# A change to a kernel

A Trainium2 kernel in raw Bass. Each change is traced through the code before it is run; then its result is given, and at the end why.

## The inputs

From the reference program:

~~~python
D_MODEL = 1024
BATCH = 1
SEQ = 256
DEPTH = 2
N_A_LAYERS = DEPTH // 2
N_B_LAYERS = DEPTH - N_A_LAYERS
CHUNK = 128
A_EXPAND = 2
A_WIDTH = A_EXPAND * D_MODEL
A_GROUPS = 16
A_GROUP_DIM = A_WIDTH // A_GROUPS
HEAD_DIM = 64
N_Q_HEADS = D_MODEL // HEAD_DIM
N_KV_HEADS = max(1, N_Q_HEADS // 8)
Q_PER_KV = N_Q_HEADS // N_KV_HEADS
B_WIDTH = N_Q_HEADS * HEAD_DIM
KV_WIDTH = N_KV_HEADS * HEAD_DIM
WINDOW = 128
ROPE_THETA = 10000.0
EPS = 1e-5
DEPTH_2 = 1
N_HEADS_NA = 8
N_HEADS_DIL = 8
D_NA = N_HEADS_NA * HEAD_DIM
D_DIL = N_HEADS_DIL * HEAD_DIM
D_MIX = D_NA + D_DIL
GRID_W = 64
NA_ROWS_MAX = 8
NA_COLS = 16
DIL_CONFIGS = ((128, 1), (512, 4), (2048, 16))
Q_BLOCK = 128
PEER_HEADS = 8
PEER_NKEYS = 128
PEER_N = PEER_NKEYS * PEER_NKEYS
PEER_DKEY = 256
PEER_TOPK = 16
PEER_TOKEN_BLOCK = 128
EPS_2 = 1e-6
_drawn_inputs = setup_inputs
def setup_inputs(seed=0):
    out = dict(first_inputs(seed))
    for name, value in second_inputs(seed + 1).items():
        if name != "x":
            out[name + "_2"] = value
    return out
def setup_inputs(seed=0):
    import zlib
    import numpy as np
    out = dict(_drawn_inputs(seed))
    spreads = {}
    factors = {'a_norm_g': 2.884,
     'a_ln_g': 7.664,
     'a_ln_b': 7.675,
     'a_bs': 3.901,
     'kv_norm_g': 5.844,
     'b_kv': 2.689,
     'b_norm_g': 5.599,
     'b_bq': 6.683,
     'b_sinks': 2.951,
     'norm1_g_2': 3.843,
     'na_rpb_2': 2.723,
     'out_norm_na_g_2': 60.495,
     'out_norm_dil_g_2': 57.524,
     'final_g_2': 22.632,
     'norm2_g_2': 15.012}
    for name, (base, spread) in spreads.items():
        noise = np.random.default_rng([zlib.crc32(name.encode()), seed]).standard_normal(out[name].shape)
        drawn = base * np.exp(spread * noise) if base else spread * noise
        out[name] = __import__('jax').numpy.asarray(drawn.astype(out[name].dtype))
    for name, factor in factors.items():
        out[name] = (out[name] * factor).astype(out[name].dtype)
    return out
~~~

## The kernel

This version passes the check below. Parts that the changes do not touch are left out, as marked.

~~~python
from contextlib import ExitStack
import numpy as np
import concourse.bass as bass
from concourse import mybir
F32 = mybir.dt.float32
F32R = mybir.dt.float32r
F16 = mybir.dt.float16
U32 = mybir.dt.uint32
I32 = mybir.dt.int32
ALU = mybir.AluOpType
ACT = mybir.ActivationFunctionType
AX_X = mybir.AxisListType.X
P = 128
T = 256
NT = T // P
# ... lines 16 to 20 left out
HD = 64
NPAIR = 8
NMOD = 6 * D // P
NK = 128
PH = 8
TOPK = 16
# ... lines 27 to 38 left out
C_WQ = C_COUT + KC
TOP = 24
OWN = 64
TD = T - OWN
ROUNDS = TD // 8
HOT = TOP + ROUNDS
EARLY = NK - 2
C_U = C_WQ + 2 * PH
# ... lines 47 to 49 left out
V_ROW = (C_U + EARLY) * P
assert C_WQ % RING == 2 and (C_U + EARLY) % RING == 0 and LATE % 4 == 0
# ... lines 52 to 56 left out
ROWS = [TOPK // (a + 1) for a in range(TOPK)]
STARTS = [sum(ROWS[:a]) for a in range(TOPK)]
NCAND = sum(ROWS)
GATE_SCALE = 2.0 ** 15
GROUPS = OWN // 4
# ... lines 62 to 73 left out
class Chain:
    def __init__(self, eng, sem):
        self.eng, self.sem, self.n = eng, sem, 0
    def mark(self, ins):
        self.n += 1
        ins.then_inc(self.sem, 1)
        return self.n
    def after(self, n):
        self.eng.wait_ge(self.sem, n)
    def __call__(self, ins):
        self.after(self.mark(ins))
# ... lines 85 to 97 left out
def two_block_kernel(nc, stream, xT, vecs, cI, cB, rows, wsT, adaT, att_bias, skT, spill, out):
    with ExitStack() as ctx:
        def sb(name, shape, dt=F32):
            return ctx.enter_context(nc.sbuf_tensor(name, shape, dt))
        def sem(name):
            return ctx.enter_context(nc.semaphore(name))
# ... lines 104 to 109 left out
        ident, iota = idio[:, 0:P], idio[:, P:2 * P]
# ... lines 111 to 120 left out
        base_hot = nc.lookup_mloc(tmp[3]).addr
        O1 = nc.alloc_sbuf_tensor_at("O1", [P, 8, NK], F32, offset=base_hot)
        O2a = nc.alloc_sbuf_tensor_at("O2a", [P, 4, NK], F16, offset=base_hot + 8 * NK * 4)
        gate_w = nc.alloc_sbuf_tensor_at("gate_w", [P, T], F32, offset=base_hot + 10 * NK * 4)
        O2b = nc.alloc_sbuf_tensor_at("O2b", [P, 2, 4, NK], F16, offset=base_hot + 12 * NK * 4)
        gate_h = gate_w[:, :].bitcast(F16).rearrange("p (t x) -> p t x", x=2)
# ... lines 127 to 132 stand in the diff
        ident_h = own_list("ident_h", 0, [P, P], F16)
        own_i1 = own_list("own_i1", 1, [P, P], F16)
        own_gate = own_list("own_gate", 2, [P, OWN])
        own_row = own_list("own_row", 3, [P, OWN], I32)
# ... lines 137 to 142 stand in the diff
        def at(name, kib, shape, dt=F32):
            off = int(kib * 1024)
            assert off + int(np.prod(shape[1:])) * 4 <= T * NK * 4, name
            return nc.alloc_sbuf_tensor_at(name, shape, dt, offset=base + off)
# ... lines 147 to 184 left out
        on = at("on", 95, [P, NT, P])
# ... lines 186 to 193 left out
        below = at("below", TOP, [P, NT * PH, TOPK, NCAND], I32)
        qt = at("qt", 68, [P, 2, T])
        sc = at("sc", 70, [P, 2, NT, NK])
        v16 = at("v16", 72, [P, NT, 2 * PH, TOPK])
        i16 = at("i16", 74, [P, NT, 2 * PH, TOPK], U32)
        cand = at("cand", 76, [P, NT * PH, NCAND])
        cid = at("cid", 79.5, [P, NT * PH, NCAND])
        best = at("best", 83, [P, NT * PH, TOPK])
# ... lines 202 to 214 stand in the diff
        fgr = at("fgr", 12, [P, D])
        yo = at("yo", 16, [P, NT, D])
        unread = at("unread", 32, [P, NT, D])
# ... lines 218 to 226 left out
        small_rc = small[:, 144:152].rearrange("p (a k) -> p a k", a=2)
        mv = small[:, 152:156]
        rstd, st0, st1 = small[:, 156:158], small[:, 158:160], small[:, 160:162]
# ... lines 230 to 239 stand in the diff
        vec_in, c_in, a_in, b_in, sk_in = sem("vec_in"), sem("c_in"), sem("a_in"), sem("b_in"), sem("sk_in")
        x_in = [sem(f"x_in{i}") for i in range(2)]
        first_in = [sem(f"first_in{i}") for i in range(2)]
# ... lines 243 to 248 left out
            sem("sum_ready"), sem("psn_ready"), sem("m_ready"), sem("root_ready"), sem("r_ready"))
        rt_ready, rtok_ready, add_ready = sem("rt_ready"), sem("rtok_ready"), sem("add_ready")
# ... lines 251 to 257 stand in the diff
        own_gated, own_turned, own_w_ready = sem("own_gated"), sem("own_turned"), sem("own_w_ready")
        fetch_in = [sem(f"fetch_in{i}") for i in range(3)]
# ... lines 260 to 282 left out
        lists_ready, lt_mm, lt_ready, exp_in, exp_ready = (
            sem("lists_ready"), sem("lt_mm"), sem("lt_ready"), sem("exp_in"), sem("exp_ready"))
# ... lines 285 to 301 left out
        def _(sp):
# ... lines 303 to 313 left out
            def half_tiles(i):
                pair, half = i % 4, slice(i // 4 * 512, i // 4 * 512 + 512)
                return stream[C_COUT + 2 * pair:C_COUT + 2 * pair + 2].rearrange("a p n -> p a n")[:, :, half]
            def place(c):
                if C_U + EARLY <= c < C_D:
                    return c + EARLY
                if C_D <= c < C_D + EARLY:
# ... lines 321 to 327 left out
            def row(lo, n):
# ... lines 329 to 336 left out
            sp.dma_start(cb[:, :], row(0, D)).then_inc(c_in, 16)
# ... lines 338 to 344 left out
            for k, loads in enumerate(later):
                for j in range(RING):
                    load(RING * (k + 1) + j)
                    if j == 1:
                        for dst, src, done in loads:
                            sp.dma_start(dst, src).then_inc(done, 16)
# ... lines 351 to 408 left out
        def _(act):
# ... lines 410 to 412 left out
            def load_ada(n, g=None):
                act.wait_ge(ada_used, up(n - 1, g, 2))
                src = adaT[n:n + 1].rearrange("a p n -> p a n") if g is None else ada_pairs[n % 2][:, bass.ds(g + n // 2, 1), :]
                act.dma_start(ada[:, n % 2:n % 2 + 1, :], src).then_inc(ada_in[n % 2], 16)
            def load_bias(m, g=None):
                act.wait_ge(s_ready, up(8 + m - 1, g, 2))
                src = att_bias[m:m + 1].rearrange("a p n -> p a n") if g is None else bias_pairs[m % 2][:, bass.ds(g + m // 2, 1), :]
                act.dma_start(bias[:, m % 2:m % 2 + 1, :], src).then_inc(bias_in[m % 2], 16)
            def hi(c, g=None):
# ... lines 422 to 425 left out
                act.activation(WH[:, slot, :], raw[:, slot, :], ACT.Copy).then_inc(h_done, 1)
# ... lines 427 to 435 left out
            for half, came, done in ((slice(0, CW // 2), first_in, half_high), (slice(CW // 2, CW), raw_in, h_done)):
                for c in range(2):
                    act.wait_ge(came[c], 16)
                    act.activation(WH[:, c, half], raw[:, c, half], ACT.Copy).then_inc(done, 1)
# ... lines 440 to 450 left out
            def v_step(q):
                act.wait_ge(chunk_done, 2 * q + 2)
                for t in range(NT):
                    act.activation(V[:, t, q * T:(q + 1) * T], ps[:, q % 2 * 2 + t, 0:T], ACT.Copy).then_inc(v_out, 1)
# ... lines 455 to 469 left out
            def y_high(n, g=None):
                act.wait_ge(yf_ready, up(n + 1, g, 2))
                act.activation(tiles(YH, n, g, 2), tmp[4 + n % 2][:, :].unsqueeze(1), ACT.Copy).then_inc(yh_ready, 1)
# ... lines 473 to 489 left out
            def sq_gained(n, g=None):
                act.wait_ge(x_ready, up(8 + n + 1, g, 4))
                act.wait_ge(sacc_done, up(8 + 2 * n - 1, g, 8))
                act.activation(tmp[4][:, :].unsqueeze(1), tiles(x, n, g, 4), ACT.Square).then_inc(sq_ready, 1)
# ... lines 494 to 496 left out
            def sq_tile(k, src, ready, value, n, g, per):
# ... lines 498 to 500 left out
                act.activation(tmp[4][:, :].unsqueeze(1), tiles(src, n, g, per), ACT.Square).then_inc(sq_ready, 1)
            def aout_after(n, g=None):
                for i, XH in enumerate((X1H, X2H)):
                    act.wait_ge(xg_ready, up(2 * n + i + 1, g, 4))
                    act.activation(tiles(XH, n, g, 2), tmp[2 * i + n % 2][:, :].unsqueeze(1),
                                   ACT.Copy).then_inc(xh_ready, 1)
# ... lines 507 to 525 left out
            act.activation(R[:, 1, :], ps[:, 7, T:2 * T], ACT.Copy).then_inc(spread_out, 1)
# ... lines 527 to 542 left out
            def pt_out(p, g, blocks):
# ... lines 544 to 546 left out
                for h in range(2):
                    act.activation(pT[:, h, 0:blocks, :].rearrange("p k t -> p (k t)"), ps[:, 6 + h, 0:blocks * P],
                                   ACT.Copy).then_inc(pt_ready, 1)
            def swa_step(m, g=None):
                if m < 8:
                    hi(C_QG + 3 + 2 * m, g)
                    if g is None and m == 2:
                        act.wait_ge(vt_mm, 1)
                        act.activation(vB[:, :, :].rearrange("p t d -> p (t d)"), ps[:, 2, T:2 * T],
                                       ACT.Copy).then_inc(v_ready, 1)
# ... lines 557 to 560 left out
                if g is not None or m >= 3:
                    act.wait_ge(yf_ready, up(AG + m - 2, g, 2))
                    act.activation(tiles(YH, m - 2, g, 2), tmp[4 + (m + 1) % 2][:, :].unsqueeze(1),
                                   ACT.Copy).then_inc(yh_ready, 1)
# ... lines 565 to 587 left out
            def gained_high(n):
                act.wait_ge(xg_ready, 2 * KC + n + 1)
                act.activation(XGH[:, n, 0:T], tmp[n % 2][:, :], ACT.Copy).then_inc(xh_ready, 1)
# ... lines 591 to 605 left out
            def vf_out(n, bank):
                act.wait_ge(chunk_done, v2_chunk(n) + 1)
                act.activation(vF[:, n, :], ps[:, bank, 0:T + 2], ACT.Copy).then_inc(vf_ready, 1)
# ... lines 609 to 639 left out
            def mix_step(m, g=None):
                if m < 8:
# ... lines 642 to 644 left out
                    act.activation(qs[:, m % 2, :], ps[:, m % 2, 0:T], ACT.Copy).then_inc(qt_ready, 1)
# ... lines 646 to 676 left out
            def norm_high(n):
                act.wait_ge(yf_ready, AG + 8 + n + 1)
                act.activation(YH[:, 1 + n, :], gained_out[n], ACT.Copy).then_inc(yh_ready, 1)
            steps(act, mix_step, 8)
            exps(15, None, False)
            for h, turned in enumerate(((pt_first, 1), (pt_mm, 16))):
# ... lines 683 to 685 left out
                act.activation(pT[:, h, 0:4, :].rearrange("p k t -> p (k t)"), ps[:, 6 + h, 0:4 * P],
                               ACT.Copy).then_inc(pt_ready, 1)
# ... lines 688 to 713 left out
            def xtok_out(i, turned):
                act.wait_ge(tr_mm, turned)
                link.mark(act.activation(xtok[:, i // 2, i % 2 * 512:i % 2 * 512 + 512], ps[:, xtok_bank(i), :], ACT.Copy))
# ... lines 717 to 725 left out
            def qt_out(n, g=None):
# ... lines 727 to 729 left out
                act.activation(qt[:, n % 2, :], ps[:, n % 2, 0:T], ACT.Copy).then_inc(qt_ready, 1)
            def sc_out(n, g=None):
# ... lines 732 to 734 left out
                act.activation(sc[:, n % 2, :, :].rearrange("p t n -> p (t n)"), ps[:, 2 + n % 2, 0:T],
                               ACT.Copy).then_inc(sc_ready, 1)
# ... lines 737 to 744 left out
            for i in range(2):
                link.mark(act.activation(g2b[:, i * 512:i * 512 + 512], ps[:, (6, 3)[i], :], ACT.Copy))
# ... lines 747 to 756 left out
            def early_gelu(j, g=None):
                act.wait_ge(chunk_done, up(C_U + j + 1, g, 4))
                act.activation(tiles(A, j, g, 4), ps[:, j % 2:j % 2 + 1, 0:T], ACT.Gelu).then_inc(gelu_ready, 1)
            def early_step(j, g=None):
                hi(C_U + 3 + j, g)
                early_gelu(j, g)
                if g is None and j == 0:
                    sc_out(2 * PH - 1)
# ... lines 765 to 782 stand in the diff
            def hot_second(e):
                o = O2b[:, e % 2, :, :].rearrange("p k n -> p (k n)")
# ... lines 785 to 788 left out
            def gates_out(e):
                act.wait_ge(gate_mm, 2 * e + 2)
                src = ps[:, gate_bank(e):gate_bank(e) + 2, :].rearrange("p b (t n) -> p (b t) n", t=4)
                act.activation(A[:, in_place(e):NK, 8 * e:8 * e + 8].rearrange("p j t -> p t j"),
                               src[:, :, in_place(e):NK], ACT.Copy, scale=1.0 / GATE_SCALE).then_inc(gate_out, 1)
            def gelu_round(m):
                j, n = TOP + m, 8 * (m + 1)
                act.wait_ge(chunk_done, C_U + j + 1)
                act.activation(ps[:, j % 2, 0:n], ps[:, j % 2, 0:n], ACT.Gelu)
# ... lines 798 to 804 stand in the diff
                    hot_second(e + 1)
                gates_out(e)
# ... lines 807 to 809 left out
            def w_high(j):
                if j >= 2 and j < NK - 1:
                    act.wait_ge(chunk_done, C_D + j - 1)
                act.activation(wv_of(j)[:, :, 0], A[:, j, 0:TD], ACT.Copy).then_inc(wh_ready, 1)
            w_high(0)
            w_high(1)
            def up_step(i, g=None):
                tm = tmp[i % 2]
                act.wait_ge(chunk_done, up(C_U + HOT + i + 1, g, 4))
                if g is not None or i >= 2:
                    act.wait_ge(w_ready, up(i - 1, g, 4))
                act.activation(tm[:, :], ps[:, i % 2, T:2 * T], ACT.Copy).then_inc(half_ready, 1)
                hi(C_U + HOT + 3 + i, g)
                act.wait_ge(pre_ready, up(i + 1, g, 4))
                act.activation(tiles(A, HOT + i, g, 4)[:, :, TD:T], tm[:, TD:T].unsqueeze(1), ACT.Gelu)
                act.activation(tm[:, 0:TD], tm[:, 0:TD], ACT.Gelu).then_inc(gelu_ready, 1)
            fours(act, LATE, up_step)
            def own_weights():
                act.wait_ge(own_turned, 1)
                for half in range(2):
                    rows_ = slice(half * OWN, (half + 1) * OWN)
                    act.activation(own_w[rows_, :], ps[rows_, 0, half * OWN:(half + 1) * OWN],
                                   ACT.Copy).then_inc(own_w_ready, 1)
            def own_compare(q):
                o = own_hot[:, 0, :, :].rearrange("p t e -> p (t e)")
                act.wait_ge(own_spread, q + 1)
                if q == 0:
                    act.wait_ge(own_part_ready, 2)
                else:
                    act.wait_ge(own_mm, q - 1)
# ... lines 840 to 845 stand in the diff
                    hi(C_D + 3 + j)
                if 0 <= j - FIRST_PICK < PICKS:
# ... lines 848 to 865 left out
                if j == NK - 4:
                    act.wait_ge(own_added, OWN)
                    act.activation(own_sum[:, :], ps[:, 2:4, :].rearrange("p b n -> p (b n)"),
                                   ACT.Copy).then_inc(own_sum_ready, 1)
            act.wait_ge(token_done, 1)
            act.activation(half_sum[:, 0:512], ps[:, 6, :], ACT.Copy).then_inc(half_sum_ready, 1)
            act.activation(small[:, 167:168], vec[:, 0:1], ACT.Sqrt, scale=0.0).then_inc(act_link, 1)
            def last_square(k, src, dst, ready):
                act.wait_ge(fy_ready, ready)
                act.activation(dst, src, ACT.Square, scale=D ** -0.5, accum_out=fsum[:, k:k + 1]).then_inc(fsum_ready, 1)
# ... lines 876 to 885 left out
            act.activation(yo[:, 1, :], sqf[:, 1, :], ACT.Copy, scale=rstd[:, 0:1]).then_inc(first_out, 1)
# ... lines 887 to 889 left out
        def _(dve):
# ... lines 891 to 911 left out
            def token_root(m):
                dve.wait_ge(root_ready, m)
                link(dve.reciprocal(rstd, st1))
# ... lines 915 to 920 left out
            for half, high, done in ((slice(0, CW // 2), half_high, half_low), (slice(CW // 2, CW), h_done, l_done)):
# ... lines 922 to 981 left out
            def sv_bias(n, g=None):
                dve.wait_ge(sv_mm, up(n + 1, g, 2))
                dve.tensor_tensor(tmp[2 + n % 2][:, :].rearrange("p (c t) -> p c t", c=NT),
                                  ps[:, 4 + n % 2, 0:T].rearrange("p (c t) -> p c t", c=NT),
                                  tiles(bsb, n, g, 2).broadcast_to([P, NT, P]), ALU.add).then_inc(svb_ready, 1)
# ... lines 987 to 1071 left out
            def soft_in(p, g, sinks, between=None):
# ... lines 1073 to 1087 left out
                if not sinks:
                    dve.tensor_reduce(negm, s[:, :, :], AX_X, ALU.min).then_inc(negm_ready, 1)
                    return
                dve.tensor_reduce(negm_h[:, :, 1], s_h[:, :, P:3 * P], AX_X, ALU.min).then_inc(mx_ready, 1)
                dve.tensor_reduce(negm_h[:, :, 0], s_h[:, :, 0:P], AX_X, ALU.min).then_inc(near_ready, 1)
# ... lines 1093 to 1098 left out
                dve.tensor_tensor(dsk.unsqueeze(1), negm.unsqueeze(1), tiles(sinkb, p, g, 2), ALU.add).then_inc(dsk_ready, 1)
            def soft_sum(p, g, sinks):
# ... lines 1101 to 1107 left out
                dve.reciprocal(small_rc[:, par, :], small_den[:, par, :]).then_inc(rc_ready, 1)
# ... lines 1109 to 1321 left out
            dve.tensor_tensor(diags[:, :, :], ident.unsqueeze(1).broadcast_to([P, KC, P]),
                              mod[:, 40:48].unsqueeze(2).broadcast_to([P, KC, P]), ALU.mult).then_inc(diag_ready, 1)
# ... lines 1324 to 1339 left out
            def top16(rows, firsts, bests, places, taken):
                a = [link.mark(dve.max(b[:, 0:8], row)) for row, b in zip(rows, bests)]
                for row, b, place, first in zip(rows, bests, places, a):
                    link.after(first)
                    link.mark(dve.max_index(place[:, 0:8], b[:, 0:8], row))
                c = [taken.mark(dve.match_replace(rest, b[:, 0:8], row, NEG)) for row, rest, b in zip(rows, firsts, bests)]
                d = []
                for rest, b, replaced in zip(firsts, bests, c):
                    taken.after(replaced)
                    d.append(link.mark(dve.max(b[:, 8:16], rest)))
                for rest, b, place, second in zip(firsts, bests, places, d):
                    link.after(second)
                    last = link.mark(dve.max_index(place[:, 8:16], b[:, 8:16], rest))
                return last
            used = Chain(dve, sc_used)
            for n in range(2 * PH):
                dve.wait_ge(sc_ready, n + 1)
                last = top16([sc[:, n % 2, t, :] for t in range(NT)], [sc2[:, t, :] for t in range(NT)],
# ... lines 1358 to 1361 left out
            R16 = NT * PH
            link.mark(dve.tensor_copy(v_second, vr[:, :, 1, :]))
            link(dve.tensor_copy(i_second, ir[:, :, 1, :]))
            steps_ = [(a, a + 1, ROWS[a], STARTS[a]) for a in range(8)] + [(8, TOPK, 1, STARTS[8])]
            for a, b, n, at0 in steps_:
# ... lines 1367 to 1369 left out
                if n > 1:
                    va, ia = va.broadcast_to([P, R16, n]), ia.broadcast_to([P, R16, n])
                elif b - a > 1:
                    vb, ib = vb.broadcast_to([P, R16, b - a]), ib.broadcast_to([P, R16, b - a])
                link.mark(dve.tensor_tensor(cand[:, :, at0:at0 + w], va, vb, ALU.add))
                link.mark(dve.scalar_tensor_tensor(out=cid[:, :, at0:at0 + w], in0=ia, scalar=float(NK), in1=ib,
                                                   op0=ALU.mult, op1=ALU.add))
            link.after(link.n)
            for r in range(1, R16, 2):
                rs = (r - 1, r)
# ... lines 1380 to 1387 stand in the diff
                                          scalar=float(NK * NK), in1=cid[:, :, :], op0=ALU.mult, op1=ALU.add))
            link(dve.tensor_tensor(below[:, :, :, :], cid[:, :, :].unsqueeze(2).broadcast_to([P, R16, TOPK, NCAND]),
                                   place_key.unsqueeze(3).broadcast_to([P, R16, TOPK, NCAND]), ALU.subtract))
            link(dve.tensor_reduce(pos[:, :, :], below[:, :, :, :].bitcast(U32), AX_X, ALU.min))
            link.mark(dve.tensor_scalar(first_u, pos[:, :, :], 7, None, ALU.logical_shift_right))
            link(dve.tensor_scalar(second_u, pos[:, :, :], NK - 1, None, ALU.bitwise_and))
# ... lines 1394 to 1411 stand in the diff
                                     op0=ALU.mult, op1=ALU.subtract).then_inc(gate_low, 1)
            dve.wait_ge(gate_low, 1)
            dve.tensor_copy(gate_l, gate_w[:, :]).then_inc(gate_packed, 1)
            dve.wait_ge(lt_ready, 1)
# ... lines 1416 to 1422 left out
            def product_round(m):
                j, n = TOP + m, 8 * (m + 1)
# ... lines 1425 to 1427 left out
            def hot_first(e, half):
                if e >= 1:
                    dve.wait_ge(gate_mm, 2 * e - 1 + half)
                dve.tensor_tensor(O1[:, 4 * half:4 * half + 4, :], iota4, of_four(i1_l, e, half),
                                  ALU.is_equal).then_inc(eq_ready, 1)
            def hot_gated(e, half):
                o = O1[:, 4 * half:4 * half + 4, :]
                dve.wait_ge(eq_ready, 2 * e + half + 1)
                if e == 0:
                    dve.wait_ge(gate_packed, 1)
                dve.tensor_tensor(o, o, of_four(gate_l, e, half), ALU.mult).then_inc(hot_ready, 1)
# ... lines 1439 to 1453 left out
            dve.wait_ge(l_done, C_U + HOT + 3)
            def w_low(j):
# ... lines 1456 to 1458 left out
                dve.tensor_tensor(wv_of(j)[:, :, 1], A[:, j, 0:TD], wv_of(j)[:, :, 0].bitcast(F32),
# ... lines 1460 to 1462 left out
            def up_step(i, g=None):
                tm = tmp[i % 2]
                dve.wait_ge(half_ready, up(i + 1, g, 4))
                dve.tensor_tensor(tm[:, :], ps[:, i % 2, 0:T], tm[:, :], ALU.add).then_inc(pre_ready, 1)
                lo(C_U + HOT + 3 + i, g)
# ... lines 1468 to 1473 stand in the diff
                if q >= 2:
                    dve.wait_ge(own_mm, q - 1)
                dve.tensor_scalar(own_hot[:, 1, :, :].rearrange("p t e -> p (t e)"), ps[:, 1, :],
                                  own_part[:, 0:1], None, ALU.is_equal).then_inc(own_hot_ready[1], 1)
            def own_pick(q):
                dve.wait_ge(own_mm, q + 1)
                if q >= 1:
                    dve.wait_ge(own_picked, q)
                for t in range(4 * q, 4 * q + 4):
                    pick = dve.scalar_tensor_tensor(out=own_dump[:, t % 4, :], in0=iota, scalar=tmp[2][:, TD + t:TD + t + 1],
                                                    in1=ps[:, 2 + q % 2, t % 4 * P:t % 4 * P + P], op0=ALU.is_equal,
                                                    op1=ALU.mult, accum_out=own_act[:, t:t + 1])
# ... lines 1486 to 1496 left out
            for j in range(NK):
# ... lines 1498 to 1510 left out
                if q == PICKS:
                    dve.wait_ge(own_picked, GROUPS)
                    dve.tensor_tensor(own_dump[:, 0, :].rearrange("p (a t) -> p a t", a=2),
                                      own_act[:, :].unsqueeze(1).broadcast_to([P, 2, OWN]),
                                      own_gate[:, :].unsqueeze(1).broadcast_to([P, 2, OWN]), ALU.mult).then_inc(own_gated, 1)
# ... lines 1516 to 1521 left out
            def last_half(h):
                cols = slice(h * 512, h * 512 + 512)
                dve.wait_ge(token_done, h + 2)
                link(dve.tensor_tensor(ps[:, 4 + h, :], ps[:, 4 + h, :], g2r[:, cols], ALU.mult))
                dve.tensor_tensor(yo[:, 0, cols], ps[:, 4 + h, :], xt2[:, 0, cols], ALU.add).then_inc(fy_ready, 1)
            def last_root(t):
                dve.wait_ge(ln_root, t + 2)
                m, y, p = (ps[:, 2 + t, k:k + 1] for k in range(3))
                link(dve.reciprocal(y, st1[:, t:t + 1]))
# ... lines 1531 to 1535 left out
            last_half(0)
            dve.wait_ge(folded, 1)
            for h in range(2):
# ... lines 1539 to 1547 stand in the diff
            last_root(1)
            dve.wait_ge(ln_r, 3)
            for h in range(2):
# ... lines 1551 to 1554 left out
        def _(pool):
# ... lines 1556 to 1562 left out
            pool.affine_select(out=ws[:, :, :], in_=ws[:, :, :], compare_op=ALU.is_ge, fill=0.0, base=0,
# ... lines 1564 to 1566 left out
            def v_affine(n, g=None):
                if g is not None or n >= 2:
                    pool.wait_ge(sv_mm, up(n - 1, g, 2))
                src = Vg[:, n] if g is None else \
# ... lines 1571 to 1573 left out
                pool.tensor_tensor(dst, src, tiles(lng, n, g, 2).broadcast_to([P, NT, P]), ALU.mult)\
                    .then_inc(vg_ready, 1)
                pool.wait_ge(vg_ready, up(n + 1, g, 2))
                pool.tensor_tensor(dst, dst, tiles(lnb, n, g, 2).broadcast_to([P, NT, P]), ALU.add)\
# ... lines 1578 to 1664 left out
            def pool_low(c, g=None):
                slot = c % RING
                pool.wait_ge(h_done, up(c + 1, g, RING))
# ... lines 1668 to 1683 stand in the diff
                    distance(e + 2)
            pool.wait_ge(gm_ready, ROUNDS)
            pool.wait_ge(prod_ready, ROUNDS)
            pool.memset(fold[:, :], 0.0).then_inc(fold_ready, 1)
            pool.wait_ge(fold_ready, 1)
            for half in range(2):
                own = slice(half * OWN, (half + 1) * OWN)
                pool.tensor_copy(fold[own, 2 * OWN:3 * OWN], ident[own, own]).then_inc(fold_ready, 1)
                pool.wait_ge(fold_ready, 2 + half)
            turns = ident.rearrange("p (m x) -> p m x", x=2)
            pool.tensor_tensor(fold[:, 0:OWN], turns[:, :, 0], turns[:, :, 1], ALU.add).then_inc(fold_ready, 1)
            def fetch(k):
                if k >= 3:
                    pool.wait_ge(own_added, k - 2)
                pool.indirect_dma_start(fetched[k % 3][:, :], None, stream.rearrange("c p n -> (c p) n"),
                                        bass.IndirectOffsetOnAxis(ap=own_row[:, k:k + 1], axis=0)
                                        ).then_inc(fetch_in[k % 3], 16)
            pool.wait_ge(row_in, 32)
            pool.wait_ge(chunk_done, C_D)
            for j in range(NK):
                c = C_D + 3 + j
                if c < NCHUNK and pool_makes(j):
                    pool.wait_ge(l_done, c)
                    pool_low(c)
# ... lines 1708 to 1710 left out
                for k in adds_at(j):
                    if k + 3 < OWN:
# ... lines 1713 to 1717 left out
        def _(pe):
            def product(out_ap, stat, mov, k0=0, first=True, last=True):
                sH, sL, mH, mL = (*stat, *mov)
                for kc in range(KC):
                    for i, (a, b) in enumerate(((sH, mH), (sH, mL), (sL, mH))):
                        mm = pe.matmul(out_ap, a(kc), b(kc), start=(first and kc == 0 and i == 0),
# ... lines 1724 to 1750 left out
            def token_spread(m, bank=7, at0=T):
                pe.wait_ge(r_ready, m)
                for t in range(NT):
                    mm = pe.matmul(ps[:, bank, at0 + t * P:at0 + (t + 1) * P], rstd[:, t:t + 1].broadcast_to([P, P]),
                                   ident, start=True, stop=True)
                mm.then_inc(psn_ready, 1)
            def turn_row(row):
                for t in range(NT):
                    mm = pe.transpose(ps[:, 7, T + t * P:T + (t + 1) * P], row[:, t * P:(t + 1) * P], ident)
# ... lines 1760 to 2121 left out
            def turn_x(i):
                t = i // 2
                for k in range(4):
                    mm = pe.transpose(ps[:, xtok_bank(i), k * P:(k + 1) * P],
                                      x[:, 4 * (i % 2) + k, t * P:(t + 1) * P], ident)
# ... lines 2127 to 2177 left out
            def early_up(j, g=None):
                if g is not None or j >= 2:
                    pe.wait_ge(gelu_ready, up(j - 1, g, 4))
                else:
                    pe.wait_ge(qt_ready, 8 + 2 * PH - 1 + j)
                feature_tile(C_U + j, g, j % 2, X1H, X1L)
# ... lines 2184 to 2198 stand in the diff
                    pe.wait_ge(gm_ready, e - 1)
                    pe.wait_ge(gate_out, e - 1)
                for n in range(8):
                    half, k = n // 4, n % 4
                    if k == 0:
                        pe.wait_ge(hot2_ready[half], e + 1)
                        pe.wait_ge(hot_ready, 2 * e + half + 1)
                    for part in (1, 0):
                        mm = pe.matmul(ps[:, gate_bank(e) + half, k * P:(k + 1) * P], O1[:, n, :].bitcast(F16).rearrange("p (i x) -> p i x", x=2)[:, :, part],
                                       (O2a, O2b[:, e % 2])[half][:, k, :], start=(part == 1), stop=(part == 0))
                    if k == 3:
                        mm.then_inc(gate_mm, 1)
                pe.wait_ge(gelu_ready, TOP + e - 1)
                if e >= 2:
                    pe.wait_ge(prod_ready, e - 1)
                feature_tile(C_U + TOP + e, None, (TOP + e) % 2, X1H, X1L)
            def up_tile(i, g=None):
                c = C_U + HOT + i
# ... lines 2217 to 2230 left out
            def part(j, t, h):
# ... lines 2232 to 2235 left out
                if t == 1:
                    both = w[:, P:TD, :].rearrange("p t x -> p (t x)")
# ... lines 2238 to 2244 left out
            def own_spread_out(q):
# ... lines 2246 to 2249 left out
                for t in range(4 * q, 4 * q + 4):
                    mm = pe.matmul(ps[:, q % 2, t % 4 * P:t % 4 * P + P],
                                   ident_h[:, P - OWN + t:P - OWN + t + 1].broadcast_to([P, P]), own_i1[:, :],
                                   start=True, stop=True)
                mm.then_inc(own_spread, 1)
            def own_values(q):
# ... lines 2256 to 2260 left out
                for t in range(4 * q, 4 * q + 4):
                    mm = pe.matmul(ps[:, 2 + q % 2, t % 4 * P:t % 4 * P + P], own_hot[:, q % 2, t % 4, :],
                                   A[:, :, TD + t], start=True, stop=True)
# ... lines 2264 to 2266 left out
            for j in range(NK - 3):
# ... lines 2268 to 2278 left out
                if j == FIRST_ADD - 1:
                    pe.wait_ge(own_gated, 1)
                    pe.transpose(ps[:, 0, 0:P], own_dump[:, 0, :], ident).then_inc(own_turned, 1)
# ... lines 2282 to 2286 left out
            pe.wait_ge(fold_ready, 4)
# ... lines 2288 to 2301 left out
def _constants():
    ident = np.eye(P, dtype=np.float32)
    iota = np.tile(np.arange(P, dtype=np.float32), (P, 1))
    half = HD // 2
# ... lines 2306 to 2391 left out
~~~

## The check

Each version is built for the chip and then run in the instruction-level simulator with its race detector on. The run must end, and the outputs must be finite and agree with the reference within bounds. A version can fail by a data race, a semaphore race, a deadlock, NaN or inf, wrong values, a read of memory that it has not written, or a refusal by the build. The simulator fills memory that was never written with NaN and refuses most reads of bytes that still belong to an earlier tile.

## Change 1, to the kernel above

~~~diff
--- before.py
+++ after.py
@@ -127,6 +127,9 @@
         assert base_hot + 20 * NK * 4 <= base
         wv_last = nc.alloc_sbuf_tensor_at("wv_last", [P, T, 2], F32R, offset=base_hot)
         own_dump = nc.alloc_sbuf_tensor_at("own_dump", [P, 4, P], F32, offset=base_hot)
+        row_far = nc.alloc_sbuf_tensor_at("row_far", [P, P], F32, offset=base_hot)
+        row_near = nc.alloc_sbuf_tensor_at("row_near", [P, P], F32, offset=base_hot + NK * 4)
+        row_at = nc.alloc_sbuf_tensor_at("row_at", [P, P], I32, offset=base_hot + 2 * NK * 4)
         fold = nc.alloc_sbuf_tensor_at("fold", [P, 3 * OWN], F32, offset=base_hot + 4 * NK * 4)
         def own_list(name, i, shape, dt=F32):
             return nc.alloc_sbuf_tensor_at(name, shape, dt, offset=base_hot + 16 * NK * 4 + i * 256)
@@ -137,6 +140,7 @@
         own_act = own_list("own_act", 4, [P, OWN])
         own_w = own_list("own_w", 5, [P, OWN])
         own_part = own_list("own_part", 6, [P, 2])
+        own_i2 = own_list("own_i2", 7, [P, P], F16)
         base_x1 = nc.lookup_mloc(X1).addr
         fetched = [nc.alloc_sbuf_tensor_at(f"fetched{i}", [P, D], F32, offset=base_x1 + i * D * 4) for i in range(3)]
         own_hot = nc.alloc_sbuf_tensor_at("own_hot", [P, 2, 4, P], F32, offset=base_x1 + 3 * D * 4)
@@ -202,13 +206,10 @@
         pos = at("pos", 84, [P, NT * PH, TOPK], U32)
         i1 = at("i1", 87, [P, NT * PH, TOPK])
         i2 = at("i2", 88, [P, NT * PH, TOPK])
-        row_at = at("row_at", 89, [P, P], I32)
-        row_far = at("row_far", 89.5, [P, P])
         sk = at("sk", 99, [P, 2, NK])
         sc2 = at("sc2", 90, [P, NT, NK])
         g2b = at("g2b", 92, [P, D])
         diags = at("diags", 100, [P, KC, P])
-        zsum = at("zsum", 91.5, [P, NT * PH])
         xtok = at("xtok", 108, [P, NT, D])
         xt2 = at("xt2", 0, [P, NT, D])
         g2r = at("g2r", 8, [P, D])
@@ -230,10 +231,12 @@
         st2, fsum = small[:, 162:163], small[:, 163:166]
         ps = ctx.enter_context(nc.psum_tensor("ps", [P, 8, 512], F32))
         gate_l, i1_l, i2_l = ps[:, 2, 0:T], ps[:, 2, T:2 * T], ps[:, 3, 0:T]
+        own_gate_l = ps[:, 3, T + P - OWN:T + P]
         v_second = ps[:, 4, 0:T].rearrange("p (r k) -> p r k", k=TOPK)
         i_second = ps[:, 4, T:2 * T].rearrange("p (r k) -> p r k", k=TOPK)
         place_key = ps[:, 5, 0:T].rearrange("p (r k) -> p r k", k=TOPK)
         first_u = ps[:, 6, 0:T].bitcast(U32).rearrange("p (r k) -> p r k", k=TOPK)
+        zsum = ps[:, 4, 0:NT * PH]
         second_u = ps[:, 6, T:2 * T].bitcast(U32).rearrange("p (r k) -> p r k", k=TOPK)
         raw_in = [sem(f"raw_in{i}") for i in range(RING)]
         h_done, l_done, chunk_done = sem("h_done"), sem("l_done"), sem("chunk_done")
@@ -251,7 +254,7 @@
         ones_ready, cb_ready = sem("ones_ready"), sem("cb_ready")
         pt_first, spread_out = sem("pt_first"), sem("spread_out")
         gate_high, gate_low, gate_packed = sem("gate_high"), sem("gate_low"), sem("gate_packed")
-        row_made, row_in, fold_ready = sem("row_made"), sem("row_in"), sem("fold_ready")
+        own_kept, row_in, fold_ready = sem("own_kept"), sem("row_in"), sem("fold_ready")
         own_spread, own_near, own_mm, own_picked = (
             sem("own_spread"), sem("own_near"), sem("own_mm"), sem("own_picked"))
         own_hot_ready, own_part_ready = [sem(f"own_hot_ready{i}") for i in range(2)], sem("own_part_ready")
@@ -765,18 +768,17 @@
             fours(act, TOP - 8, early_step)
             act.wait_ge(exp_in, 1)
             act.activation(best[:, :, :], best[:, :, :], ACT.Exp).then_inc(exp_ready, 1)
-            for j in range(TOP - 8, TOP - 2):
+            for j in range(TOP - 8, TOP - 3):
                 early_step(j)
+            act.activation(ident_h[:, :], ident, ACT.Copy)
+            act.wait_ge(lists_ready, 1)
+            act.activation(own_i1[:, :], i1[:, PH:2 * PH, :].rearrange("p h k -> p (h k)"), ACT.Copy)
+            act.activation(own_i2[:, :], i2[:, PH:2 * PH, :].rearrange("p h k -> p (h k)"), ACT.Copy).then_inc(own_kept, 1)
             act.wait_ge(lt_mm, 1)
-            act.activation(own_gate[:, :], gate_l[:, TD:T], ACT.Copy)
             act.activation(gate_h[:, :, 1], gate_l, ACT.Copy, scale=GATE_SCALE).then_inc(gate_high, 1)
+            act.activation(own_gate[:, :], own_gate_l, ACT.Copy)
             act.activation(tmp[2][:, :], i2_l, ACT.Copy).then_inc(lt_ready, 1)
-            act.activation(own_i1[:, :], i1[:, PH:2 * PH, :].rearrange("p h k -> p (h k)"), ACT.Copy)
-            act.activation(ident_h[:, :], ident, ACT.Copy)
-            act.wait_ge(row_made, 1)
-            for half in range(2):
-                act.dma_start(own_row[half * OWN:(half + 1) * OWN, :],
-                              row_at[P - OWN:P, half * OWN:(half + 1) * OWN]).then_inc(row_in, 16)
+            early_step(TOP - 3)
             early_step(TOP - 2)
             hi(C_U + 3 + TOP - 1)
             act.wait_ge(spill_done, 32)
@@ -798,7 +800,6 @@
                 act.activation(A[:, j, n:T], ps[:, j % 2, n:T], ACT.Gelu).then_inc(gelu_ready, 1)
             hot_second(0)
             early_gelu(TOP - 1)
-            act.wait_ge(row_in, 32)
             for e in range(ROUNDS):
                 hi(C_U + TOP + 3 + e)
                 if e + 1 < ROUNDS:
@@ -840,6 +841,10 @@
                 act.activation(o, ps[:, 0, :], ACT.Square, bias=own_part[:, 1:2]).then_inc(own_near, 1)
                 act.wait_ge(own_near, q // 2 + 1)
                 act.activation(o, o, ACT.Relu, bias=ones[:, 0:1], scale=-1.0).then_inc(own_hot_ready[0], 1)
+            act.wait_ge(own_part_ready, 1)
+            for half in range(2):
+                act.dma_start(own_row[half * OWN:(half + 1) * OWN, :],
+                              row_at[P - OWN:P, half * OWN:(half + 1) * OWN]).then_inc(row_in, 16)
             last_row = D + 3 * AW + P + 32
             for j in range(NK):
                 if C_D + 3 + j < NCHUNK:
@@ -1380,8 +1385,8 @@
                 last = top16([cand[:, k, :] for k in rs], [sc2[:, k % 2, 0:NCAND] for k in rs],
                              [best[:, k, :] for k in rs], [pos[:, k, :] for k in rs], link)
             link.after(last)
-            link(dve.tensor_copy(zsum[:, :], best[:, :, 0]))
-            dve.tensor_tensor(best[:, :, :], best[:, :, :], zsum[:, :].unsqueeze(2).broadcast_to([P, R16, TOPK]),
+            link(dve.tensor_copy(zsum, best[:, :, 0]))
+            dve.tensor_tensor(best[:, :, :], best[:, :, :], zsum.unsqueeze(2).broadcast_to([P, R16, TOPK]),
                               ALU.subtract).then_inc(exp_in, 1)
             link.mark(dve.tensor_scalar(place_key, pos[:, :, :], float(NK * NK), None, ALU.mult))
             link(dve.scalar_tensor_tensor(out=cid[:, :, :], in0=iota[:, 0:NCAND].unsqueeze(1).broadcast_to([P, R16, NCAND]),
@@ -1394,18 +1399,10 @@
             link.mark(dve.tensor_copy(i1[:, :, :], first_u))
             link(dve.tensor_copy(i2[:, :, :], second_u))
             dve.wait_ge(exp_ready, 1)
-            link(dve.tensor_reduce(zsum[:, :], best[:, :, :], AX_X, ALU.add))
-            link(dve.reciprocal(zsum[:, :], zsum[:, :]))
-            dve.tensor_tensor(best[:, :, :], best[:, :, :], zsum[:, :].unsqueeze(2).broadcast_to([P, R16, TOPK]),
+            link(dve.tensor_reduce(zsum, best[:, :, :], AX_X, ALU.add))
+            link(dve.reciprocal(zsum, zsum))
+            dve.tensor_tensor(best[:, :, :], best[:, :, :], zsum.unsqueeze(2).broadcast_to([P, R16, TOPK]),
                               ALU.mult).then_inc(lists_ready, 1)
-            i1_own, i2_own = (a[:, PH:2 * PH, :].rearrange("p h k -> p (h k)") for a in (i1, i2))
-            link.mark(dve.tensor_scalar(row_far[:, :], i2_own, float(EARLY), 2.0 * P, ALU.is_ge, ALU.mult))
-            link(dve.scalar_tensor_tensor(out=sc2[:, 1, :], in0=i2_own, scalar=float(P), in1=i1_own, op0=ALU.mult, op1=ALU.add))
-            dve.scalar_tensor_tensor(out=row_at[:, :], in0=sc2[:, 1, :], scalar=float(V_ROW), in1=row_far[:, :],
-                                     op0=ALU.add, op1=ALU.add).then_inc(row_made, 1)
-            dve.tensor_tensor_reduce(sc2[:, 0, :], ident, iota, 1.0, 0.0, ALU.mult, ALU.add, own_part[:, 0:1]).then_inc(own_part_ready, 1)
-            dve.wait_ge(own_part_ready, 1)
-            dve.tensor_scalar(own_part[:, 1:2], own_part[:, 0:1], -1.0, None, ALU.mult).then_inc(own_part_ready, 1)
             dve.wait_ge(lt_mm, 1)
             dve.wait_ge(gate_high, 1)
             dve.scalar_tensor_tensor(out=gate_h[:, :, 0], in0=gate_l, scalar=GATE_SCALE, in1=gate_h[:, :, 1],
@@ -1468,6 +1465,16 @@
                 dve.wait_ge(gelu_ready, up(HOT + i + 1, g, 4))
                 a = tiles(A, HOT + i, g, 4)[:, :, 0:TD]
                 dve.tensor_tensor(a, tm[:, 0:TD].unsqueeze(1), a, ALU.mult).then_inc(w_ready, 1)
+            dve.wait_ge(own_kept, 1)
+            link.mark(dve.tensor_scalar(row_far[:, :], own_i2[:, :], float(EARLY), 2.0 * P, ALU.is_ge, ALU.mult))
+            link(dve.scalar_tensor_tensor(out=row_near[:, :], in0=own_i2[:, :], scalar=float(P), in1=own_i1[:, :],
+                                          op0=ALU.mult, op1=ALU.add))
+            link(dve.scalar_tensor_tensor(out=row_at[:, :], in0=row_near[:, :], scalar=float(V_ROW), in1=row_far[:, :],
+                                          op0=ALU.add, op1=ALU.add))
+            dve.tensor_tensor_reduce(row_far[:, :], ident, iota, 1.0, 0.0, ALU.mult, ALU.add,
+                                     own_part[:, 0:1]).then_inc(own_part_ready, 1)
+            dve.wait_ge(own_part_ready, 1)
+            dve.tensor_scalar(own_part[:, 1:2], own_part[:, 0:1], -1.0, None, ALU.mult).then_inc(own_part_ready, 1)
             fours(dve, LATE, up_step)
             def own_compare(q):
                 dve.wait_ge(own_spread, q + 1)
@@ -1539,9 +1546,9 @@
                 link.mark(gained(h))
             link.after(link.n)
             dve.tensor_tensor(yo[:, 1, :], yo[:, 1, :], xt2[:, 1, :], ALU.add).then_inc(fy_ready, 1)
+            last_half(1)
             dve.wait_ge(fsum_ready, 2)
             dve.tensor_scalar(ps[:, 2, 0:1], fsum[:, 0:1], EPS_B, None, ALU.add).then_inc(ln_m, 1)
-            last_half(1)
             last_root(0)
             dve.wait_ge(fsum_ready, 3)
             dve.tensor_scalar(ps[:, 3, 0:1], fsum[:, 1:2], fsum[:, 2:3], EPS_B, ALU.add, ALU.add).then_inc(ln_m, 1)
@@ -1668,16 +1675,17 @@
                 pool.tensor_tensor(WL[:, slot, :], raw[:, slot, :], WH[:, slot, :].bitcast(F32),
                                    ALU.subtract).then_inc(l_done, 1)
             fours(pool, 2 * PH + TOP - 4, lambda n, g=None: pool_low(C_WQ + 3 + n, g))
-            for n in range(3):
-                pool_low(C_U + TOP - 1 + n)
-            pool.wait_ge(lt_ready, 1)
+            pool_low(C_U + TOP - 1)
             def distance(e):
                 if e >= 2:
                     pool.wait_ge(gate_mm, 2 * e - 2)
                 pool.tensor_tensor(O2b[:, e % 2, :, :], iota4, of_four(tmp[2], e, 1), ALU.subtract).then_inc(dist_ready, 1)
+            pool.wait_ge(lt_ready, 1)
             distance(0)
+            pool_low(C_U + TOP)
+            distance(1)
+            pool_low(C_U + TOP + 1)
             pool_low(C_U + TOP + 2)
-            distance(1)
             for e in range(ROUNDS):
                 pool_low(C_U + TOP + 3 + e)
                 if e + 2 < ROUNDS:
@@ -2184,15 +2192,15 @@
                 if g is None and j == 0:
                     key_scores(2 * PH - 1)
             fours(pe, TOP - 4, early_up)
-            for j in range(TOP - 4, TOP - 2):
-                early_up(j)
+            early_up(TOP - 4)
+            def turn_list(out_ap, src, t):
+                return pe.transpose(out_ap, src[:, t * PH:(t + 1) * PH, :].rearrange("p h k -> p (h k)"), ident)
             pe.wait_ge(lists_ready, 1)
             for row, src in ((gate_l, best), (i1_l, i1), (i2_l, i2)):
                 for t in range(NT):
-                    mm = pe.transpose(row[:, t * P:(t + 1) * P],
-                                      src[:, t * PH:(t + 1) * PH, :].rearrange("p h k -> p (h k)"), ident)
-            mm.then_inc(lt_mm, 1)
-            for j in range(TOP - 2, TOP):
+                    turn_list(row[:, t * P:(t + 1) * P], src, t)
+            turn_list(ps[:, 3, T:T + P], best, NT - 1).then_inc(lt_mm, 1)
+            for j in range(TOP - 3, TOP):
                 early_up(j)
             for e in range(ROUNDS):
                 if e >= 2:
~~~

### Trace

1. The diff, in order.
 - Hunk 1: `row_far` and `row_at` move to `base_hot` + 0 and 1024 bytes, and a new `row_near` is placed at 512 (512 each).
 - Hunk 2: new `own_i2`, F16, list slot 7.
 - Hunk 3: drops the old `row_at`, `row_far` and `zsum` from the A region.
 - Hunk 4: `own_gate_l` in PSUM bank 3, columns 320:384; `zsum` in bank 4, columns 0:16.
 - Hunk 5: semaphore `row_made` becomes `own_kept`.
 - Hunks 6 to 8, ACT: the own copies come earlier, `early_step(TOP - 3)` moves behind `lt_ready`, and the `own_row` DMAs move behind the up steps.
 - Hunks 9 to 11, DVE: `zsum` as a PSUM operand; the row arithmetic and `own_part` move to just before `fours(dve, LATE, up_step)`.
 - Hunk 12, DVE: `last_half(1)` comes before the first `ln_m`.
 - Hunk 13, Pool: order of `distance` and `pool_low`.
 - Hunk 14, PE: the list transposes come one tile earlier, with a seventh transpose.

2. Space. `own_i2` starts at 16·512 + 7·256 = 9984 and takes 128·2 = 256 bytes, ending at 10240 = 20·512, exactly the bound in `assert base_hot + 20 * NK * 4 <= base`. `own_part` ends at 9728 + 8. `O2b` ends at 6144 + 2048 = 8192, below the lists. `fold` begins at 2048 and `row_at` ends at 1536. The layout of the tensors originally beneath the lists is left out; no printed access conflicts.

3. `zsum` in PSUM. It shares bytes with `v_second`. Is `v_second` still needed? Its reads make `cand`, and `link.after(link.n)` closes them before the candidate rounds; the copy to `zsum` follows `link.after(last)`. The second writing, `tensor_reduce(zsum, ...)`, follows `exp_ready`, which ACT gives only after `exp_in`, so the subtraction that reads `zsum` has completed. Each DVE instruction has at most one PSUM tensor input, and all are fp32, which satisfies the Trainium skill's PSUM page: one PSUM tensor input, 4-byte writes. The tiles PE runs meanwhile use banks 0 and 1, and the gate banks start only after the lists. Closed.

4. The seventh transpose. `turn_list(ps[:, 3, T:T + P], best, NT - 1)` puts tokens 128..255 at columns 256..383. Tokens 192..255 are columns 320..383, and `own_gate_l` is `T + P - OWN : T + P` = 320:384. This equals the old `gate_l[:, TD:T]`. It shares bank 3 with `i2_l`, but each transpose overwrites and only clears bits, so `i2_l` data remains. `lt_mm` sits on the last transpose; the PSUM page says matmuls complete in program order, so all seven are covered.

5. Bank conflict between ACT and DVE? ACT's scaled copy reads bank 2 and increments `gate_high`. DVE waits `gate_high` before its own read of bank 2, while ACT goes on to bank 3 (`own_gate`, then `tmp[2]`). The next PE tiles (21..23) write banks 0 and 1. DVE waits `lt_ready` before the hot rounds. No conflict; the old early read of bank 2 has gone.

6. Deadlock round the lists. ACT runs early steps 16..20, the last needing `chunk_done` C_U + 21. PE runs tiles 0..20, since `fours(pe, TOP - 4, ...)` is followed by `early_up(20)`, before it waits on `lists_ready`. DVE gives `lists_ready` after `exp_ready`, which ACT gave before step 16. ACT then waits `lists_ready` and `lt_mm`, both reachable. Pool's `fours` reaches C_WQ + 38 = C_U + 22; `pool_low(C_U + 23)` needs `hi(C_U + 23)`, made in step 20. Pool then waits `lt_ready`, which needs none of its later chunks: PE tiles 21..23 use chunks up to C_U + 23. `pool_low(C_U + 24)` needs `hi` from step 21, C_U + 25 from step 22, C_U + 26 from the separate `hi`. `distance(0)` and `distance(1)` keep their `dist_ready` order and take different `O2b` halves. No cycle.

7. The own copies. `own_i1` and `own_i2` read `i1` and `i2`, which DVE finished (`link`) before `lists_ready`; ACT waits that. Values 0..127 are exact in F16. `own_kept` is on the last copy; the skill's PSUM page states the ScalarE queue is strict FIFO, so `own_i1` is done too. The first later writes over `i1` at 87 KiB are ACT's own `gates_out`, which waits `gate_mm`; that follows DVE's wait for `lt_ready`, an ACT increment behind these reads.

8. Row arithmetic. DVE waits `own_kept`. `row_far` and `row_near` are made and waited through `link`, then `row_at` = near + V_ROW + far: the old formula, and exact in fp32 at this size. `tensor_tensor_reduce(row_far, ...)` overwrites `row_far` only after `link` closed its last read. Its `own_part_ready` increment therefore means `row_at` has landed. ACT's `wait_ge(own_part_ready, 1)` is met only by that increment, since the second comes after a wait on the first. ACT's later wait for 2 still covers `own_part[:, 1:2]`.

9. Are the bytes at `base_hot` free? They belong to `O1`, read by PE up to round ROUNDS − 1 = 23. ACT's `gates_out(e)` waits `gate_mm` 2e + 2, and DVE's last product uses that round's gates; the wait inside `product_round` is left out. Pool's `fold`, also inside `O1`'s 4096 bytes, relies on `gm_ready` and `prod_ready` at ROUNDS. DVE's row writes come after those products in its own queue, so the printed structure orders them. In the up phase the temporaries are `tmp[0]` and `tmp[1]`, below `tmp[3]`.

10. `own_dump` shares these bytes: slot t % 4 = 2 is 1024..1535, exactly `row_at`. Can DVE's first `own_pick` overwrite `row_at` while the ACT DMA still reads it? ACT issuing the DMAs earlier proves nothing about completion. Pool has `pool.wait_ge(row_in, 32)` before its first `pool_low` of the down phase. PE consumes the down chunks in order, and `l_done` is a running count, with Pool waiting `l_done` ≥ c before chunk c. Once a chunk made by Pool precedes the first pick, PE's `own_mm` follows `row_in`, and DVE's `own_pick` waits `own_mm`. `pool_makes` and `FIRST_PICK` are left out, so this ordering depends on an unseen number, and remains the one open risk.

11. Moved `row_in`. The old ACT wait protected `row_at` inside A from `gates_out`; `row_at` is no longer there, so removing the wait loses nothing. Pool still waits 32 = 2·16 before any fetch reads `own_row`. ACT reaches the DMAs after the up steps, and these need no Pool chunk made after Pool's wait: Pool next waits `chunk_done` C_D, that is, the end of those steps. No cycle.

12. Tail. `fy_ready` still rises as `last_half(0)`, `yo[:, 1]`, `last_half(1)`; nothing between them increments it. `last_half(1)` waits `token_done` 3, a PE product, and writes bank 5 and `yo[:, 0, 512:]`, while `ln_m` writes bank 2. An ACT step that waits `ln_m` is merely met later. Nothing printed makes `token_done` depend on `ln_m`.

13. Weighing. No certain fault was found. The riskiest new access is `own_dump` over `row_at`, ordered by `pool.wait_ge(row_in, 32)` ahead of the down chunks; a lesser one is the `O1` bytes, ordered by the products. If something fails, a race at step 10 is the likeliest; the forecast is that the version passes.

Verdict before the run: it passes the check (chance of passing: 79 in 100).

### Result

The version failed with a data race.

~~~text
RaceCondition: Single-core race (core 0)
WRITE(own_dump_54) without proper synchronization with prior op READ(row_at_57) that updates row_in to 16, but this WRITE only waited on row_in >= 0. The prior op is SDMA packets on HWDGE queue of Activation (qActDynamicHW) engines 0,1,2,3,4,5,6,7,8,9,10,11,12,13,14,15 (#61 on engine 0).
Prior Instruction I-2310 : ACT DMACopy wait:S[own_part_ready]>=1 out=[dt.int32@own_row_62_set:[[64, 64], [1, 64]]] in=[dt.int32@row_at_57_set+8192:[[128, 64], [1, 64]]] queue=qActDynamicHW mode=Copy oob_is_err=True cce_op=AluOpType.bypass single_packet=False ant_dge_precooked=False  update:S[row_in]+=16
Current Instruction I-5549 : DVE TensorScalarPtr out=[dt.float32@own_dump_54_set+256:[[512, 128], [1, 128]], dt.float32@own_act_63_set+2:[[64, 128], [1, 1]]] in=[dt.float32@idio_set+128:[[256, 128], [1, 128]], dt.float32@tmp2_set+194:[[256, 128], [1, 1]], dt.float32@ps_set+1280:[[4096, 128], [1, 128]]] op0=AluOpType.is_equal reverse0=False op1=AluOpType.mult reverse1=False apply_transpose=False is_tensor_scalar_addr=False is_scalar_tensor_tensor=True is_tensor_tensor_scan=False negate_second_output=False 
~~~

## Trying a fix

Step 10 found this fault. I-2310 reads `row_at` and adds to `row_in`; I-5549, the `own_pick` instruction of t = 2, writes `own_dump` having waited only for `row_in` >= 0. DVE itself must wait for 32, both DMAs, before its first pick.

~~~diff
--- before.py
+++ after.py
@@ -1484,4 +1484,6 @@
                                   own_part[:, 0:1], None, ALU.is_equal).then_inc(own_hot_ready[1], 1)
             def own_pick(q):
+                if q == 0:
+                    dve.wait_ge(row_in, 32)
                 dve.wait_ge(own_mm, q + 1)
                 if q >= 1:
~~~

Two DMAs add 16 each to `row_in`, so 32 means that both have read `row_at`, and every pick follows that wait in DVE's queue. ACT issues them needing only the first `own_part_ready`, which DVE gives before the up steps, so no cycle arises. The remaining risk is a second race that this one hid, for instance at the old `O1` bytes or in `wv_last`, whose writes probably come after the picks. A pass is likely. Chance of passing: 85 in 100.

The patched version passed the check.

The run confirms that no other fault was hidden behind this one in the simulator; the patched version was not run on a chip. The patch cures the race. Slots 0 and 1 of `own_dump` now wait too, although only slot 2 covers `row_at`.

"needing only the first `own_part_ready`" is false: ACT's DMAs also stand behind its up steps. DVE's up steps precede its picks, so no cycle follows. The `wv_last` order was guessed from left-out lines.

## Why change 1 failed

The rule, from the Trainium skill's DMA page, is that only the full completion count shows a DMA finished. An engine whose compute overwrites the DMA's source therefore has to know on its own path that the DMA has finished, and no route through Pool's or PE's waits carried that to DVE.

Before the change `row_at` lay in A, away from `own_dump`, and ACT waited `row_in` 32 before the rounds.

A chip is exposed too: an overwrite before the read would put wrong indices in `own_row` and fetch wrong rows. How often that timing occurs was not measured.

The trace in hindsight. Step 10 found the exact pair and asked the right question, then leaned on a conditional: "Once a chunk made by Pool precedes the first pick, PE's `own_mm` follows `row_in`". `pool_makes` and `FIRST_PICK` were never seen, yet step 13 calls the access "ordered by `pool.wait_ge(row_in, 32)`". The message refutes that.

Pool's `row_in` wait guards fetches that read `own_row`; nothing printed ties it to PE's first `own_mm`.

Step 11 judged the removed ACT wait by `row_at`'s old place only. "Removing the wait loses nothing" overlooks that the new place has a new later writer, `own_dump`.

Step 9 leaves out `wv_last`, whose 2048 bytes also cover `row_at`; that layout remains in the patched version. The order over the `O1` bytes rests on a wait in left-out lines of `product_round`; the race detector raised no objection to it in the patched version.

To carry over. When a change moves a DMA's source buffer onto bytes that another engine later writes, find a wait on the full completion count on that writer's path. A wait held by a third engine counts only if each link from it to the writer is shown.
